# A change to a kernel

A Trainium2 kernel in raw Bass. Each change is traced through the code before it is run; then its result is given, and at the end why.

## The inputs

From the reference program:

~~~python
D_MODEL = 2048
BATCH = 1
SEQ = 256
DEPTH = 1
FOX_HEADS = 8
FOX_HEAD_DIM = 128
FOX_WIDTH = FOX_HEADS * FOX_HEAD_DIM
ATTN_BLOCK = 128
MLSTM_HEADS = 4
MLSTM_QK_DIM = 128
MLSTM_V_DIM = 256
MLSTM_QK_WIDTH = MLSTM_HEADS * MLSTM_QK_DIM
MLSTM_V_WIDTH = MLSTM_HEADS * MLSTM_V_DIM
MLSTM_CONV = 4
MLSTM_CHUNK = 128
MIX_WIDTH = FOX_WIDTH + MLSTM_V_WIDTH
IN_SPLITS = (FOX_WIDTH, FOX_WIDTH, FOX_WIDTH, FOX_HEADS, MLSTM_QK_WIDTH, MLSTM_QK_WIDTH, MLSTM_V_WIDTH, MLSTM_HEADS, MLSTM_HEADS, MLSTM_V_WIDTH)
IN_WIDTH = 3 * FOX_WIDTH + FOX_HEADS + 2 * MLSTM_QK_WIDTH + 2 * MLSTM_V_WIDTH + 2 * MLSTM_HEADS
PEER_HEADS = 8
PEER_KEY_DIM = 256
PEER_N_KEYS = 128
PEER_TOPK = 16
PEER_N_EXPERTS = PEER_N_KEYS * PEER_N_KEYS
PEER_TOKEN_BLOCK = 128
NORM_EPS = 1e-6
MEM_LEN = 256
RMS_EPS = 1e-6
DN_HEAD_DIM = 128
DN_WIDTH = D_MODEL // 2
DN_HEADS = DN_WIDTH // DN_HEAD_DIM
DN_CONV = 4
DN_CHUNK = 64
RW_HEAD_DIM = 64
RW_WIDTH = D_MODEL - DN_WIDTH
RW_DECAY_LORA = 64
def setup_inputs(seed=0):
    out = dict(first_inputs(seed))
    for name, value in second_inputs(seed + 1).items():
        if name != "x":
            out[name + "_2"] = value
    return out
def setup_inputs(seed=0):
    import zlib
    import numpy as np
    out = dict(_drawn_inputs(seed))
    spreads = {}
    factors = {'mlstm_conv_b': 3.554,
     'mlstm_i_bias': 8.0,
     'mix_norm_w_2': 2.85,
     'dn_norm_w_2': 7.809,
     'rw_w2_2': 8.0,
     'rw_a0_2': 3.142,
     'rw_a2_2': 3.395,
     'rw_k_k_2': 4.561,
     'rw_k_a_2': 3.991,
     'rw_ln_w_2': 21.824,
     'rw_ln_b_2': 23.434,
     'xa_norm_w_2': 8.0,
     'mem_norm_w_2': 8.0,
     'ffn_norm_w_2': 12.386,
     'final_norm_w_2': 21.137}
    for name, (base, spread) in spreads.items():
        noise = np.random.default_rng([zlib.crc32(name.encode()), seed]).standard_normal(out[name].shape)
        drawn = base * np.exp(spread * noise) if base else spread * noise
        out[name] = jnp.asarray(drawn.astype(out[name].dtype))
    for name, factor in factors.items():
        out[name] = (out[name] * factor).astype(out[name].dtype)
    return out
~~~

## The kernel

This version passes the check below. Parts that the changes do not touch are left out, as marked.

~~~python
from contextlib import ExitStack
import numpy as np
import concourse.bass as bass
from concourse import mybir
F32 = mybir.dt.float32
F22 = mybir.dt.float32r
U32 = mybir.dt.uint32
I32 = mybir.dt.int32
ALU = mybir.AluOpType
ACT = mybir.ActivationFunctionType
AX = mybir.AxisListType
P = 128
T = 256
NT = T // P
D = 2048
KT = D // P
BLK = 512
EPS = 1e-6
NEG = -1e30
FH, MH, MV = 8, 4, 256
# ... lines 21 to 26 stand in the diff
DECAY = float(np.exp(-0.5))
STREAM = [("win", 12), ("wout", 4), ("wq", 4), ("peer", 2 * EB), ("dn", 8), ("small", 1), ("rw", 6),
          ("out2", 4), ("xk", 1), ("xv", 1), ("xq", 1), ("xo", 1), ("ffn", 2 * FB)]
SLOT0, _n = {}, 0
for _name, _groups in STREAM:
    SLOT0[_name] = _n
# ... lines 33 to 36 left out
UNIT0, DVE0, ACT0 = {}, {}, {}
_u, _d, _a = 0, 2, 2
for _name, _units, _dv, _ac in UNITS:
    UNIT0[_name], DVE0[_name], ACT0[_name] = _u, _d, _a
# ... lines 41 to 76 left out
class Own:
    def __init__(self, eng, order):
        self.eng, self.order, self.n = eng, order, {}
    def tell(self, ins, sem):
        self.n[id(sem)] = self.n.get(id(sem), 0) + 1
        ins.then_inc(sem, 1)
    def done(self, ins, sem=None):
        sem = self.order if sem is None else sem
        self.tell(ins, sem)
        self.eng.wait_ge(sem, self.n[id(sem)])
def build(nc, a, out):
    ctx = ExitStack()
    with ctx:
        base = nc.sbuf_base + (-nc.sbuf_base) % 32
        ctx.enter_context(nc.sbuf_tensor("all", [P, 53184 + 8], F32))
        def sb(name, off, cols, dt=F32):
# ... lines 93 to 99 left out
        ring = [sb(f"ring{i}", 4096 + 2048 * i, 4 * BLK)[:, :].rearrange("p (k n) -> p k n", k=4) for i in range(4)]
        CT = sb("constants", 12288, 3912)
        AR0 = 16200
        AR = sb("arena", AR0, 36984)
        ID, ONES, IOTA, SM = CT[:, 0:128], CT[:, 128:256], CT[:, 256:384], CT[:, 384:704]
# ... lines 105 to 107 left out
        WGH, WGL = half_words("w_gates", AR0 + 31008, 256)
        AH = [sb(f"act_high{i}", AR0 + 28672 + 2048 * i, 1024, F22) for i in range(2)]
# ... lines 110 to 116 stand in the diff
            def __missing__(self, name):
                if name in STEP:
                    return self[STEP[name][0]]
                self[name] = ctx.enter_context(nc.semaphore(name))
                return self[name]
# ... lines 122 to 127 stand in the diff
            n = int(np.prod(dims))
            assert off + n <= 36984
            v = AR[:, off:off + n]
            if len(dims) == 2:
                v = v.rearrange("p (a b) -> p a b", a=dims[0])
            if len(dims) == 3:
                v = v.rearrange("p (a b c) -> p a b c", a=dims[0], b=dims[1])
            if len(dims) == 4:
                v = v.rearrange("p (a b c d) -> p a b c d", a=dims[0], b=dims[1], c=dims[2])
            return v
        def bc(ap, n):
            return ap.unsqueeze(len(ap.shape)).broadcast_to([*ap.shape, n])
        def rep(ap, n):
            return ap.unsqueeze(1).broadcast_to([ap.shape[0], n, *ap.shape[1:]])
# ... lines 142 to 211 left out
        SF = av(34048, NT, PH, TOPK)
# ... lines 213 to 215 left out
        SEL = av(35072, 2, NT, P)
        IF = av(35584, NT, 16, TOPK)
        GS = av(36096, 4, NT, PH)
        GA = av(36160, NT, P)
        OH = av(20480, P, TOPK)
# ... lines 221 to 233 stand in the diff
        YT = av(8192, KT, T)
        LW = av(32816, T + 1)
# ... lines 236 to 293 left out
        def flat(ap):
            n = len(ap.shape)
            if n == 3:
                return ap.rearrange("p a b -> p (a b)")
            if n == 4:
                return ap.rearrange("p a b c -> p (a b c)")
            return ap
        def stage2_loads(sp, slots, two_layer):
# ... lines 302 to 305 left out
            for t in range(NT):
                sp.wait_ge(ev["final"], t + 1)
                sp.dma_start(out[t * P:(t + 1) * P, :], X[:, t, :]).then_inc(ev["stored"], 16)
            sp.wait_ge(ev["stored"], 16 * NT)
        @block.sync
        def _(sp):
            def slots(name, base, groups, rows=None, width=2048):
                w = a[name]
                def one(i, s, n):
                    if not isinstance(n, int) or n >= 4:
                        sp.wait_ge(ev["split_low"], n - 3)
                    src = w[bass.ds(4 * i + s, 1)].rearrange("a p b -> (a p) b")
                    sp.dma_start(flat(ring[s])[:, 0:width], src).then_inc(slot_full[s], 16)
# ... lines 319 to 331 left out
            def two_layer(first, second, base, blocks):
                u, v = a[first], a[second]
                def four(w, i, n):
                    for s in range(4):
# ... lines 336 to 370 stand in the diff
            sp.dma_start(ROW, a["rows"].partition_broadcast(P)).then_inc(ev["consts1"], 16)
            sp.dma_start(flat(WG), a["w_gates"]).then_inc(ev["consts1"], 16)
            slots("win", SLOT0["win"], 12)
            slots("wout", SLOT0["wout"], 4)
# ... lines 375 to 381 stand in the diff
                nc.gpsimd.tensor_tensor(AOFS[c][:, q], At[:, 4 * q:4 * q + 4, :],
                                        level.broadcast_to([P, 4, P]), ALU.mult).then_inc(ev["inv_off"], 1)
            for l in range(1, 7):
                for q in range(4):
# ... lines 386 to 391 stand in the diff
            pool.wait_ge(ev["norm_root"], 4)
# ... lines 393 to 411 left out
        def _(pool):
# ... lines 413 to 438 left out
            o.done(nc.gpsimd.memset(COL16[:, 15:16], 1.0))
# ... lines 440 to 445 stand in the diff
            o.done(nc.scalar.activation(TM[:, 0:2, :], TM[:, 0:2, :], ACT.Exp, scale=-1.0))
# ... lines 447 to 463 left out
        def two_act(act, name, blocks, func, high):
            base = SLOT0[name]
            h = PQ[:, 0:2, :].rearrange("p a b -> p (a b)")
            gated = ev[name + "_gated"]
            def hidden(used_by):
                act.wait_ge(used, used_by)
                nc.scalar.activation(HID, h, func).then_inc(ev[name + "_acted"], 1)
            def hidden_high(b, par):
                act.wait_ge(gated, b + 1)
                nc.scalar.copy(AH[par][:, :], HID).then_inc(ev[name + "_high"], 1)
            def block(n, b, par):
                for s in range(4):
                    high(n + s, s)
                high(n + 4, 0)
                high(n + 5, 1)
                hidden(n + 4)
# ... lines 480 to 491 stand in the diff
                for par in range(2):
                    block(16 * i + (base + 4 + 8 * par), 2 * i + (1 + par), 1 - par)
# ... lines 494 to 499 stand in the diff
                    act.nop().then_inc(ev["inv_m1_out"], 1)
            with act.Fori(1, 7, 1) as l:
# ... lines 502 to 507 left out
        def stage2_act(act, o, half, freed, sums, high, highs, split_rows):
# ... lines 509 to 543 left out
            act.wait_ge(ev["dve_free"], DVE0["dn"] + 8)
            o.tell(nc.scalar.activation(ZT[:, 0, :], ZT[:, 0, :], ACT.Silu), ev["z_silu"])
            act.wait_ge(used, SLOT0["out2"])
# ... lines 547 to 621 left out
        def rw_act(act, o, hf, half, freed):
# ... lines 623 to 626 left out
            for n, (dst, bias) in enumerate(((LDX, "w0"), (AA, "a0"), (GATE, None))):
                act.wait_ge(ev["lora_mm"], 3 * hf + n + 1)
                for j in range(J):
                    b = 2 * (n % 2) + j // 2
                    src = PQ[:, b, (j % 2) * T:(j % 2 + 1) * T]
# ... lines 632 to 638 left out
            for n in range(9):
                act.wait_ge(ev["decay_arg"], 9 * hf + n + 1)
                cols = slice(0, 1024) if n < 3 else slice(512 * ((n + 1) % 2), 512 * ((n + 1) % 2 + 1))
# ... lines 642 to 659 left out
        def _(act):
# ... lines 661 to 666 left out
            def high(n, s, w=2048):
                act.wait_ge(slot_full[s], 4 * n + (16 - 4 * s))
                if not isinstance(n, int) or n >= 2:
                    act.wait_ge(used, n - 1)
                nc.scalar.copy(WH[s % 2][:, 0:w], flat(ring[s])[:, 0:w]).then_inc(ev["split_high"], 1)
            def highs(name, j, slots, w=2048):
                for s in slots:
                    high(SLOT0[name] + 4 * j + s, s, w)
# ... lines 675 to 748 left out
            for j in range(4):
                if j < 3:
                    highs("wq", j + 1, (0, 1))
                ps = half("wq", j)
# ... lines 753 to 776 stand in the diff
            o.done(v.tensor_tensor(RC, GT[:, :, 8:12], B, ALU.subtract))
            o.done(v.tensor_tensor(DGM.rearrange("p c h s -> p (c h) s"), rep(ID, 8),
# ... lines 779 to 817 left out
            dve.wait_ge(o.order, o.n[id(o.order)])
# ... lines 819 to 823 left out
            for c in range(NT):
                for h in range(MH):
# ... lines 826 to 846 stand in the diff
            o.done(v.tensor_scalar(PA.bitcast(U32), PFU, 4, None, ALU.logical_shift_right))
            o.done(v.tensor_scalar(PB.bitcast(U32), PFU, 15, None, ALU.bitwise_and))
            o.done(v.tensor_copy(flat(PA), flat(PA.bitcast(U32))))
            o.done(v.tensor_copy(flat(PB), flat(PB.bitcast(U32))))
            i16 = IF.rearrange("p t (h q) k -> p t h q k", q=2)
            for t in range(NT):
# ... lines 853 to 865 stand in the diff
            o.done(v.tensor_tensor(GA.rearrange("p t (h k) -> p (t h) k", k=TOPK), SF.rearrange("p t h k -> p (t h) k"),
                                   bc(GS[:, 2].rearrange("p t h -> p (t h)"), TOPK), ALU.mult), ev["gate_ready"])
            dve.wait_ge(*nth("hk_turned", 1))
# ... lines 869 to 898 stand in the diff
            def add(nb, done, before):
                dve.wait_ge(used, done)
                if nb == 0:
                    dve.wait_ge(ev["dve_free"], before)
                cols = slice(BLK * nb, BLK * (nb + 1))
                v.tensor_tensor(X[:, :, cols], X[:, :, cols], PP[:, (UNIT0[name] + nb) % 2],
                                ALU.add).then_inc(ev["dve_free"], 1)
            def block(n, b, i, par, before, first=False):
# ... lines 907 to 918 left out
                low(n + 6, 2)
                hidden_low(b, par)
# ... lines 921 to 929 stand in the diff
            with dve.Fori(0, blocks // 2 - 1, 1) as i:
                for par in range(2):
# ... lines 932 to 944 left out
            dve.wait_ge(ev["dve_free"], d0 + 4 * blocks)
            o.n[id(ev["dve_free"])] = d0 + 4 * blocks
        def inverse_dve(dve, o, v, c, A, At, Ti, Tt, ready):
            for q in range(4):
# ... lines 949 to 953 left out
                v.tensor_tensor(Tt[:, m, :], rep(ID, 4), Tt[:, m, :], ALU.subtract).then_inc(ev["inv_new"], 1)
            dve.wait_ge(ev["inv_new"], 28 * c + 4)
            with dve.Fori(1, 7, 1) as l:
                def update(q):
# ... lines 958 to 961 left out
                    v.tensor_tensor(Tt[:, m, :], Tt[:, m, :], PP[:, q % 2, 0, :].rearrange("p (m j) -> p m j", m=4),
                                    ALU.subtract).then_inc(ev["inv_new"], 1)
# ... lines 964 to 966 left out
        def stage2_dve(dve, o, v, half, freed, turn_out, turn_out_y, scale_rows, add_pair, low, lows):
# ... lines 968 to 980 left out
            def conv(j, tap):
                c = 4 * (j % 2)
                if tap == 0:
                    dve.wait_ge(ev["dve_free"], DVE0["dn"] + j + 1)
# ... lines 985 to 1276 left out
        def _(dve):
# ... lines 1278 to 1284 left out
            def low(n, s, w=2048):
                dve.wait_ge(ev["split_high"], n + 1)
                v.tensor_tensor(WL[s % 2][:, 0:w], flat(ring[s])[:, 0:w], WH[s % 2][:, 0:w].bitcast(F32),
                                ALU.subtract).then_inc(ev["split_low"], 1)
            def lows(name, j, slots, w=2048):
                for s in slots:
                    low(SLOT0[name] + 4 * j + s, s, w)
            def turn_out(i, weights):
                first = turn_out.rows
# ... lines 1294 to 1324 left out
            def add_pair(name, j):
                dve.wait_ge(used, SLOT0[name] + 4 * (j + 1))
                cols = slice(BLK * j, BLK * (j + 1))
# ... lines 1328 to 1439 left out
            for j in range(4):
                if j < 3:
                    lows("wq", j + 1, (0, 1))
                ps = half("wq", j)
# ... lines 1444 to 1459 stand in the diff
            pe.wait_ge(ev["fox_out"], FH)
# ... lines 1461 to 1494 left out
        def passes(mm, out, stat, mov, start, stop):
            mm(out, stat[0], mov[0], start=start, stop=False, skip_group_check=True)
            mm(out, stat[0], mov[1], start=False, stop=False, skip_group_check=True)
            return mm(out, stat[1], mov[0], start=False, stop=stop, skip_group_check=True)
        def weights(s):
            return [w[s % 2][:, :].rearrange("p (k n) -> p k n", k=4) for w in (WH, WL)]
        def second(pe, mm, name, buf, n, d):
            for nb in range(4):
                pe.wait_ge(ev["dve_free"], d + nb)
                pe.wait_ge(ev["split_low"], n + (nb + 1))
                w = weights(nb)
                for t in range(NT):
                    for k in range(4):
                        c = slice(k * T + t * P, k * T + (t + 1) * P)
# ... lines 1509 to 1534 stand in the diff
                    first_layer(pe, mm, hid, 16 * i + (base + 4 + 8 * par))
                    pe.wait_ge(ready, 2 * i + (par + 1))
                    second(pe, mm, name, (AH[par], AL[par]), 16 * i + (base + 8 + 8 * par), 8 * i + (DVE0[name] - 1 + 4 * par))
            pe.wait_ge(acted, blocks - 1)
            first_layer(pe, mm, hid, base + 8 * blocks - 12)
            for b in (blocks - 2, blocks - 1):
                pe.wait_ge(ready, b + 1)
                n = base + 8 * blocks - (8 if b == blocks - 2 else 4)
                second(pe, mm, name, (AH[b % 2], AL[b % 2]), n, DVE0[name] - 1 + 4 * b)
        def inverse_pe(pe, mm, c, Ti, Tt):
            if c == 0:
                for _ in range(2):
                    pe.nop().then_inc(ev["inv_m1"], 1)
                    pe.nop().then_inc(ev["inv_t"], 1)
            with pe.Fori(1, 7, 1) as l:
                def first(q):
# ... lines 1551 to 1573 left out
        def stage2_pe(pe, mm, product, turn):
# ... lines 1575 to 1578 left out
            pair = PP[:, UNIT0["small"] % 2]
            pe.wait_ge(ev["dve_free"], DVE0["small"] - 1)
            pe.wait_ge(ev["act_free"], ACT0["small"] - 1)
            for s in range(4):
                w = [x[s % 2][:, 0:4 * 272].rearrange("p (k n) -> p k n", k=4) for x in (WH, WL)]
                pe.wait_ge(ev["split_low"], SLOT0["small"] + s + 1)
                for k in range(4):
                    kt = 4 * s + k
# ... lines 1587 to 1707 left out
        def rw_pe(pe, mm, product, hf):
# ... lines 1709 to 1740 left out
            for m in range(16):
                t, j, e = m // 8, (m % 8) // 2, m % 2
                rows = slice(64 * e, 64 * e + 64)
# ... lines 1744 to 1796 left out
        def _(pe):
            o = Own(pe, ev["pe_order"])
            mm = nc.tensor.matmul
            def group(name, j, pair, feat):
# ... lines 1801 to 1803 left out
                for s in range(4):
                    pe.wait_ge(ev["split_low"], 4 * j + (SLOT0[name] + s + 1))
                    w = weights(s)
                    for k in range(4):
                        kt = 4 * s + k
# ... lines 1809 to 1830 left out
            def turn(tiles=16, src=SCN):
                e = ev["rows_out"] if tiles == 16 else ev["y_out"]
                out0 = turn.out if tiles == 16 else 0
                for t in range(NT):
                    pe.wait_ge(ev["tp_scaled"], turn.rows + 1)
                    turn.rows += 1
                    for g in range(tiles // 4):
                        if t == 1:
                            pe.wait_ge(e, out0 + g + 1)
                        for n in range(4):
                            kt = 4 * g + n
# ... lines 1842 to 1868 left out
            pe.wait_ge(ev["dve_free"], 2 + 12)
# ... lines 1870 to 1900 left out
            pe.wait_ge(ev["act_free"], ACT0["peer"])
            pe.wait_ge(ev["dve_free"], DVE0["peer"])
            for n in range(8):
                t, g = n // 4, n % 4
                if t == 1:
                    pe.wait_ge(*nth("scores_out", n - 3))
                for m in range(4):
                    hq = 4 * g + m
# ... lines 1909 to 1935 stand in the diff
    return w.reshape(k // BLK, 4, P, n // BLK, BLK).transpose(3, 0, 2, 1, 4).reshape(-1, P, 4 * BLK)
def second_of(w):
# ... lines 1938 to 2000 left out
~~~

## The check

Each version is built for the chip and then run in the instruction-level simulator with its race detector on. The run must end, and the outputs must be finite and agree with the reference within bounds. A version can fail by a data race, a semaphore race, a deadlock, NaN or inf, wrong values, a read of memory that it has not written, or a refusal by the build. The simulator fills memory that was never written with NaN and refuses most reads of bytes that still belong to an earlier tile.

## Change 1, to the kernel above

~~~diff
--- before.py
+++ after.py
@@ -21,6 +21,9 @@
 PH, NK, TOPK = 8, 128, 16
 EB = NK // 4
 FB = 4 * D // BLK
+NSEL, NG = 8, 8
+TG = T // NG
+NU = NSEL + NG + 1
 DH = 8
 QK_SCALE = float(P) ** -0.5
 RW_EPS = 64e-5
@@ -110,7 +113,8 @@
         AL = [sb(f"act_low{i}", AR0 + 29696 + 2048 * i, 1024, F22) for i in range(2)]
         PP = ctx.enter_context(nc.psum_tensor("pairs", [P, 2, 2, BLK], F32))
         PQ = ctx.enter_context(nc.psum_tensor("quad", [P, 4, BLK], F32))
-        g_dram = nc.dram_tensor("gates_spilled", [4, P, P * 64], F32, kind="Internal").ap()
+        g_dram = nc.dram_tensor("gates_spilled", [NG, P, P * TG], F32, kind="Internal").ap()
+        h_dram = nc.dram_tensor("hidden_spilled", [NU, P, 1024], F32, kind="Internal").ap()
         X = X_[:, :].rearrange("p (t d) -> p t d", t=NT)
         XTH, XTL = (x[:, :].rearrange("p (k t) -> p k t", k=KT) for x in (XTH_, XTL_))
         class Signals(dict):
@@ -122,6 +126,11 @@
         ev = Signals()
         def nth(name, n):
             return ev[name], STEP[name][1] + n
+        U0 = SLOT0["peer"]
+        def u_slot(b):
+            return U0 + 4 * b if isinstance(b, int) and b < NU else U0 + 4 * NU + 4 * (NU - 1) + 8 * (b - NU)
+        def v_slot(b):
+            return U0 + 4 * NU + 4 * b if isinstance(b, int) and b < NU - 1 else u_slot(b + 1) + 4
         used = ev["weights_used"]
         slot_full = [ev[f"slot_full{i}"] for i in range(4)]
         def av(off, *dims):
@@ -221,13 +230,15 @@
         OH2 = av(22528, P, TOPK)
         IO32 = SM[:, 32:160].bitcast(I32)
         CW = av(24576, NT, PH, 256)
-        GST = [av(8192, P, 64), av(16384, P, 64)]
-        A0 = av(24576, 2, 4, P)
-        B0 = av(25600, 2, 4, P)
-        HKT = av(26624, 3 * T)
+        GST = [av(20480, P, TG), av(24576, P, TG)]
+        A0 = av(28672, 2, 4, P)
+        B0 = av(29696, 2, 4, P)
+        HKT = av(30720, 3 * T)
+        STAGE = [av(16384, 1024), av(17408, 1024)]
         HK = HKT.rearrange("p (w t) -> p w t", w=3)
-        GBK = [av(32768 + 1024 * i, 4, 4, 64) for i in range(2)]
-        HID = av(34816, 1024)
+        GBK = [av(32768 + 1024 * i, NG, 4, TG) for i in range(2)]
+        HIDB = [av(34816 + 1024 * i, 1024) for i in range(2)]
+        HID = HIDB[0]
         CIN = av(16384, 8, T + 3)
         QKV = av(18456, 24, T)
         ZT = av(24600, NT, DH * P)
@@ -336,35 +347,61 @@
                         sp.wait_ge(ev["split_low"], n + s - 3)
                         src = w[bass.ds(4 * i + s, 1)].rearrange("a p b -> (a p) b")
                         sp.dma_start(flat(ring[s]), src).then_inc(slot_full[s], 16)
-                def gates(b, i, par):
-                    src = g_dram[:, :, bass.ds(256 * b, 256)].rearrange("q p n -> p q n")
-                    sp.dma_start(GBK[par].rearrange("p q j t -> p q (j t)"), src).then_inc(ev[f"gates_in{par}"], 16)
                 four(u, 0, base)
                 four(u, 1, base + 4)
-                if first == "pu":
-                    rows = lambda q: GST[q % 2].rearrange("p j t -> p (j t)")
-                    for q in range(3):
-                        sp.wait_ge(ev["bank_empty"], 2 + 16 * (q + 1))
-                        sp.dma_start(g_dram[q], rows(q)).then_inc(ev[f"gates_stored{q % 2}"], 16)
-                    sp.wait_ge(ev["bank_empty"], 2 + 16 * 4)
-                    sp.dma_start(g_dram[3, :, 0:512], rows(3)[:, 0:512]).then_inc(ev["gates_first"], 16)
-                    sp.wait_ge(ev["gates_stored0"], 32)
-                    sp.wait_ge(ev["gates_stored1"], 16)
-                    sp.wait_ge(ev["gates_first"], 16)
-                    gates(0, 0, 0)
-                    gates(1, 0, 1)
-                    sp.dma_start(g_dram[3, :, 512:64 * P], rows(3)[:, 512:64 * P]).then_inc(ev["gates_stored1"], 16)
                 with sp.Fori(0, blocks // 2 - 1, 1) as i:
                     for par in range(2):
                         b = 2 * i + par
                         four(v, b, base + 8 + 16 * i + 8 * par)
                         four(u, b + 2, base + 12 + 16 * i + 8 * par)
-                        if first == "pu":
-                            sp.wait_ge(ev["gates_stored1"], 32)
-                            sp.wait_ge(ev["peer_gated"], b + 1)
-                            gates(b + 2, 0, par)
                 four(v, blocks - 2, base + 8 * blocks - 8)
                 four(v, blocks - 1, base + 8 * blocks - 4)
+            def peer_loads():
+                def four(w, i, n):
+                    for s in range(4):
+                        sp.wait_ge(ev["split_low"], n + s - 3)
+                        src = a[w][bass.ds(4 * i + s, 1)].rearrange("a p b -> (a p) b")
+                        sp.dma_start(flat(ring[s]), src).then_inc(slot_full[s], 16)
+                def gates(b, par):
+                    src = g_dram[:, :, bass.ds(4 * TG * b, 4 * TG)].rearrange("q p n -> p q n")
+                    sp.dma_start(GBK[par].rearrange("p q j t -> p q (j t)"), src).then_inc(ev[f"gates_in{par}"], 16)
+                def next_gates(b, par):
+                    sp.wait_ge(ev["peer_gated"], b + 1)
+                    gates(b + 2, par)
+                for b in range(NSEL + 1):
+                    four("pu", b, u_slot(b))
+                for q in range(NG):
+                    four("pu", NSEL + 1 + q, u_slot(NSEL + 1 + q))
+                    sp.wait_ge(ev["bank_empty"], 2 + (T // 4 // NG) * (q + 1))
+                    rows = GST[q % 2].rearrange("p j t -> p (j t)")
+                    if q < NG - 1:
+                        sp.dma_start(g_dram[q], rows).then_inc(ev[f"gates_stored{q % 2}"], 16)
+                    else:
+                        sp.dma_start(g_dram[q, :, 0:8 * TG], rows[:, 0:8 * TG]).then_inc(ev["gates_first"], 16)
+                sp.wait_ge(ev["gates_stored0"], 16 * NG // 2)
+                sp.wait_ge(ev["gates_stored1"], 16 * (NG // 2 - 1))
+                sp.wait_ge(ev["gates_first"], 16)
+                gates(0, 0)
+                gates(1, 1)
+                sp.dma_start(g_dram[NG - 1, :, 8 * TG:P * TG], rows[:, 8 * TG:P * TG]).then_inc(ev["gates_stored1"], 16)
+                four("pv", 0, v_slot(0))
+                sp.wait_ge(ev["gates_stored1"], 16 * NG // 2)
+                with sp.Fori(0, (NU - 1) // 2 - 1, 1) as i:
+                    for par in range(2):
+                        four("pv", 2 * i + (1 + par), 8 * i + (v_slot(0) + 4 + 4 * par))
+                        next_gates(2 * i + par, par)
+                four("pv", NU - 2, v_slot(NU - 2))
+                next_gates(NU - 3, (NU - 3) % 2)
+                n = u_slot(NU)
+                four("pu", NU, n)
+                next_gates(NU - 2, (NU - 2) % 2)
+                four("pv", NU - 1, n + 4)
+                with sp.Fori(0, (EB - NU - 1) // 2, 1) as i:
+                    for par in range(2):
+                        four("pu", 2 * i + (NU + 1 + par), 16 * i + (n + 8 + 8 * par))
+                        next_gates(2 * i + (NU - 1 + par), (NU - 1 + par) % 2)
+                        four("pv", 2 * i + (NU + par), 16 * i + (n + 12 + 8 * par))
+                four("pv", EB - 1, U0 + 8 * EB - 4)
             for t in range(NT):
                 sp.dma_start(X[:, t, :], a["x"][t * P:(t + 1) * P, :]).then_inc(ev["x_loaded"], 16)
             sp.dma_start(COL1, a["cols1"]).then_inc(ev["consts1"], 16)
@@ -375,7 +412,7 @@
             slots("wq", SLOT0["wq"], 4)
             sp.wait_ge(ev["tp_scaled"], 6)
             sp.dma_start(flat(KEYS), a["keys"]).then_inc(ev["keys_in"], 16)
-            two_layer("pu", "pv", SLOT0["peer"], EB)
+            peer_loads()
             stage2_loads(sp, slots, two_layer)
         def inverse_pool(pool, c, At):
             def between(q, level):
@@ -386,6 +423,17 @@
                     if l >= 2:
                         pool.wait_ge(ev["inv_m1"], 4 * l + (24 * c - 5 + q))
                     between(q, LVA[:, l:l + 1, :])
+        def peer_pool(pool):
+            par = lambda b: b % 2
+            for b in range(NU):
+                pool.wait_ge(ev["peer_acted"], b + 1)
+                pool.dma_start(h_dram[b], STAGE[par(b)]).then_inc(ev[f"hidden_stored{par(b)}"], 16)
+            pool.wait_ge(*nth("hk_ready", 1))
+            for b in range(NU):
+                pool.wait_ge(ev[f"hidden_stored{par(b)}"], 16 * (b // 2 + 1))
+                if b >= 2:
+                    pool.wait_ge(ev["peer_ready"], b - 1)
+                pool.dma_start(HIDB[par(b)], h_dram[b]).then_inc(ev[f"hidden_in{par(b)}"], 16)
         def stage2_pool(pool, o):
             pool.wait_ge(ev["peer_ready"], EB)
             pool.dma_start(FNW, a["fnw1"].partition_broadcast(P)).then_inc(ev["fnw_in"], 16)
@@ -440,6 +488,7 @@
             o.done(nc.gpsimd.memset(MQK[:, :, 0:3], 0.0))
             o.done(nc.gpsimd.memset(MV1[:, :, :, MV:MV + 1], 1.0))
             masks()
+            peer_pool(pool)
             stage2_pool(pool, o)
         def gates_act(act, o):
             act.wait_ge(*nth("gate_abs", 1))
@@ -480,12 +529,8 @@
                 high(n + 6, 2)
                 hidden_high(b, par)
                 high(n + 7, 3)
-            if name == "peer":
-                act.wait_ge(ev["rows_used"], T // 4 + 2)
-                act.wait_ge(ev["gates_stored0"], 32)
-            if name != "peer":
-                high(base + 2, 2)
-                high(base + 3, 3)
+            high(base + 2, 2)
+            high(base + 3, 3)
             hidden(base + 4)
             hidden_high(0, 0)
             with act.Fori(0, blocks // 2 - 1, 1) as i:
@@ -494,6 +539,79 @@
             block(base + 8 * blocks - 12, blocks - 1, 1)
             for s in range(4):
                 high(base + 8 * blocks - 4 + s, s)
+        def peer_act(act, o, high):
+            pair = lambda b: PP[:, b % 2].rearrange("p a b -> p (a b)")
+            def spilled(b):
+                act.wait_ge(used, u_slot(b) + 4)
+                if b >= 2:
+                    act.wait_ge(ev[f"hidden_stored{b % 2}"], 16 * (b // 2))
+                nc.scalar.activation(STAGE[b % 2], pair(b), ACT.Gelu).then_inc(ev["peer_acted"], 1)
+            def hidden(n, b, par):
+                act.wait_ge(used, n)
+                nc.scalar.activation(HIDB[par], PQ[:, 0:2, :].rearrange("p a b -> p (a b)"), ACT.Gelu
+                                     ).then_inc(ev["peer_acted"], 1)
+            def hidden_high(b, par):
+                act.wait_ge(ev["peer_gated"], b + 1)
+                nc.scalar.copy(AH[par][:, :], HIDB[par]).then_inc(ev["peer_high"], 1)
+            def seconds(n, b, par):
+                high(n + 2, 2)
+                hidden_high(b + 1, 1 - par)
+                high(n + 3, 3)
+                high(n + 4, 0)
+                high(n + 5, 1)
+            def both(n, b, par, last=False):
+                high(n + 2, 2)
+                high(n + 3, 3)
+                high(n + 4, 0)
+                high(n + 5, 1)
+                hidden(n + 4, b + 1, 1 - par)
+                high(n + 6, 2)
+                hidden_high(b + 1, 1 - par)
+                high(n + 7, 3)
+                high(n + 8, 0)
+                high(n + 9, 1)
+            for k in range(2, 4 * NSEL + 1):
+                high(U0 + k, k % 4)
+                if k % 4 == 1:
+                    spilled(k // 4 - 1)
+                if k == 25:
+                    act.wait_ge(*nth("gate_arg", 1))
+                    o.tell(nc.scalar.activation(flat(SF), flat(SF), ACT.Exp), ev["gate_exp"])
+            for _ in range(2):
+                act.nop().then_inc(ev["bank_empty"], 1)
+            for q in range(NG):
+                gview = GST[q % 2].rearrange("p j t -> p t j")
+                if q >= 2:
+                    act.wait_ge(ev[f"gates_stored{q % 2}"], 16 * (q // 2))
+                for k in range(8):
+                    act.wait_ge(ev["rows_used"], 8 * q + k + 3)
+                    nc.scalar.copy(gview[:, 4 * k:4 * k + 4, :],
+                                   PQ[:, 2 + k % 2, :].rearrange("p (t j) -> p t j", t=4)).then_inc(ev["bank_empty"], 1)
+                    if k % 2 == 1:
+                        n = 4 * (NSEL + q) + k // 2 + 1
+                        high(U0 + n, n % 4)
+                    if k == 3:
+                        spilled(NSEL + q - 1)
+            n = v_slot(0)
+            high(n - 3, 1)
+            spilled(NU - 2)
+            high(n - 2, 2)
+            high(n - 1, 3)
+            hidden_high(0, 0)
+            high(n, 0)
+            high(n + 1, 1)
+            spilled(NU - 1)
+            with act.Fori(0, (NU - 1) // 2, 1) as i:
+                for par in range(2):
+                    seconds(8 * i + (n + 4 * par), 2 * i + par, par)
+            n, b = u_slot(NU), NU - 1
+            both(n, b, b % 2)
+            with act.Fori(0, (EB - NU - 1) // 2, 1) as i:
+                for par in range(2):
+                    both(16 * i + (n + 8 + 8 * par), 2 * i + (b + 1 + par), (b + 1 + par) % 2)
+            n = U0 + 8 * EB - 4
+            high(n + 2, 2)
+            high(n + 3, 3)
         def inverse_act(act, c):
             if c == 0:
                 for _ in range(2):
@@ -753,24 +871,12 @@
                 freed(nc.scalar.copy(flat(PQT[:, 4 * j + 2:4 * j + 4, :]), ps))
                 if j < 3:
                     highs("wq", j + 1, (2, 3))
+            high(U0, 0)
+            high(U0 + 1, 1)
             for n in range(8):
                 act.wait_ge(*nth("scores_mm", n + 1))
                 o.tell(nc.scalar.copy(flat(SC)[:, BLK * n:BLK * (n + 1)], PQ[:, n % 4, :]), ev["scores_out"])
-            highs("peer", 0, range(4))
-            act.wait_ge(*nth("gate_arg", 1))
-            o.tell(nc.scalar.activation(flat(SF), flat(SF), ACT.Exp), ev["gate_exp"])
-            for _ in range(2):
-                act.nop().then_inc(ev["bank_empty"], 1)
-            for q in range(4):
-                gview = GST[q % 2].rearrange("p j t -> p t j")
-                if q >= 2:
-                    act.wait_ge(ev[f"gates_stored{q % 2}"], 16)
-                with act.Fori(0, 8, 1) as i:
-                    for b in range(2):
-                        act.wait_ge(ev["rows_used"], 2 * i + (16 * q + b + 3))
-                        nc.scalar.copy(gview[:, bass.ds(8 * i + 4 * b, 4), :],
-                                       PQ[:, 2 + b, :].rearrange("p (t j) -> p t j", t=4)).then_inc(ev["bank_empty"], 1)
-            two_act(act, "peer", EB, ACT.Gelu, high)
+            peer_act(act, o, high)
             stage2_act(act, o, half, freed, sums, high, highs, split_rows)
         def mlstm_dve(dve, o, v):
             B = CS[:, 0:2, 12:16]
@@ -826,21 +932,28 @@
                     ins = v.scalar_tensor_tensor(MIX[:, c, 1024 + MV * h:1024 + MV * (h + 1)], NUM[:, c, h, 0:MV],
                                                  MREC[:, c, h:h + 1], MO[:, c, MV * h:MV * (h + 1)], ALU.mult, ALU.mult)
                 o.tell(ins, ev["mix_ready"])
-        def select_dve(dve, o, v, lows):
+        def select_dve(dve, o, v, low):
+            slot = iter(range(4 * NSEL))
+            def more():
+                k = next(slot, None)
+                if k is not None:
+                    low(U0 + k, k % 4)
+            more()
+            more()
             dve.wait_ge(*nth("scores_out", 8))
             I16U, PFU = I16.bitcast(U32), PF.bitcast(U32)
             rows = [(SC[:, t, n, :], SW[:, t, n, :], S16[:, t, n, :], I16U[:, t, n, :]) for t in range(NT) for n in range(16)]
-            top16(o, v, rows)
-            lows("peer", 0, range(2))
+            top16(o, v, rows, more, 16)
             o.done(v.tensor_copy(flat(IF), flat(I16U)))
             s16 = S16.rearrange("p t (h q) k -> p t h q k", q=2)
             for t in range(NT):
                 for h in range(PH):
                     ins = v.tensor_tensor(CD[:, t, h, :].rearrange("p (a b) -> p a b", a=TOPK), bc(s16[:, t, h, 0, :], TOPK),
                                           rep(s16[:, t, h, 1, :], TOPK), ALU.add)
+                more()
             o.done(ins)
             rows = [(CD[:, t, h, :], CW[:, t, h, :], SF[:, t, h, :], PFU[:, t, h, :]) for t in range(NT) for h in range(PH)]
-            top16(o, v, rows)
+            top16(o, v, rows, more, 8)
             o.done(v.tensor_copy(GS[:, 0], SF[:, :, :, 0]))
             o.done(v.tensor_tensor(SF.rearrange("p t h k -> p (t h) k"), SF.rearrange("p t h k -> p (t h) k"),
                                    bc(GS[:, 0].rearrange("p t h -> p (t h)"), TOPK), ALU.subtract), ev["gate_arg"])
@@ -853,13 +966,13 @@
                 for q, place in ((0, PA), (1, PB)):
                     o.done(v.tensor_tensor(OH, bc(place[:, t].rearrange("p h k -> p (h k)"), TOPK), rep(IOTA[:, 0:TOPK], P),
                                            ALU.is_equal))
+                    more()
                     for h in range(PH):
                         ins = v.tensor_tensor(OH2[:, TOPK * h:TOPK * (h + 1), :], OH[:, TOPK * h:TOPK * (h + 1), :],
                                               rep(i16[:, t, h, q, :], TOPK), ALU.mult)
                     o.done(ins)
                     o.done(v.tensor_reduce(SEL[:, q, t, :], OH2, AX.X, ALU.add), ev["sel_ready"])
-                if t == 0:
-                    lows("peer", 0, (2, 3))
+                    more()
             dve.wait_ge(*nth("gate_exp", 1))
             o.done(v.tensor_reduce(GS[:, 1], SF, AX.X, ALU.add))
             o.done(v.reciprocal(GS[:, 2], GS[:, 1]))
@@ -869,30 +982,107 @@
             o.tell(v.tensor_copy(HKT[:, 0:512], PQ[:, 2, :]), o.order)
             dve.wait_ge(o.order, o.n[id(o.order)])
             o.done(v.tensor_copy(HKT[:, 512:768], PQ[:, 3, 0:256]), ev["hk_ready"])
-        def top16(o, v, rows):
+        def top16(o, v, rows, more, every):
             def wave(make):
-                for r in rows:
+                for n, r in enumerate(rows):
                     ins = make(*r)
+                    if n % every == every - 1:
+                        more()
                 o.done(ins)
             wave(lambda s, w, top, idx: v.max(top[:, 0:8], s))
             wave(lambda s, w, top, idx: v.max_index(idx[:, 0:8], top[:, 0:8], s))
             wave(lambda s, w, top, idx: v.match_replace(w, top[:, 0:8], s, -3e38))
             wave(lambda s, w, top, idx: v.max(top[:, 8:16], w))
             wave(lambda s, w, top, idx: v.max_index(idx[:, 8:16], top[:, 8:16], w))
+        def peer_dve(dve, o, v, low):
+            d0 = DVE0["peer"]
+            def gate(b, par, came):
+                dve.wait_ge(ev[f"gates_in{par}"], came)
+                hid = HIDB[par].rearrange("p (j q t) -> p j q t", j=4, q=NG)
+                g = GBK[par].rearrange("p q j t -> p j q t")
+                for j in range(4):
+                    ins = v.tensor_tensor(hid[:, j], hid[:, j], g[:, j], ALU.mult)
+                ins.then_inc(ev["peer_gated"], 1)
+            def hidden_low(b, par):
+                dve.wait_ge(ev["peer_high"], b + 1)
+                v.tensor_tensor(AL[par][:, :], HIDB[par], AH[par][:, :].bitcast(F32), ALU.subtract
+                                ).then_inc(ev["peer_ready"], 1)
+            def add(nb, done, before):
+                dve.wait_ge(used, done)
+                if nb == 0:
+                    dve.wait_ge(ev["dve_free"], before)
+                cols = slice(BLK * nb, BLK * (nb + 1))
+                v.tensor_tensor(X[:, :, cols], X[:, :, cols], PP[:, (UNIT0["peer"] + nb) % 2],
+                                ALU.add).then_inc(ev["dve_free"], 1)
+            def seconds(n, b, par, came, before):
+                low(n + 1, 1)
+                dve.wait_ge(ev[f"hidden_in{1 - par}"], came)
+                gate(b + 1, 1 - par, came)
+                add(0, n + 1, before)
+                low(n + 2, 2)
+                hidden_low(b + 1, 1 - par)
+                add(1, n + 2, None)
+                low(n + 3, 3)
+                add(2, n + 3, None)
+                low(n + 4, 0)
+                add(3, n + 4, None)
+            def both(n, b, par, came, before):
+                for k in range(1, 6):
+                    low(n + k, k % 4)
+                dve.wait_ge(ev["peer_acted"], b + 2)
+                gate(b + 1, 1 - par, came)
+                add(0, n + 5, before)
+                low(n + 6, 2)
+                hidden_low(b + 1, 1 - par)
+                add(1, n + 6, None)
+                low(n + 7, 3)
+                add(2, n + 7, None)
+                low(n + 8, 0)
+                add(3, n + 8, None)
+            with dve.Fori(0, NG, 1) as i:
+                for s in range(4):
+                    for b in range(2):
+                        k = 2 * s + b
+                        dve.wait_ge(ev["rows_used"], 8 * i + (k + 1))
+                        for t in range(4):
+                            at_ = TG * i + (4 * k + t)
+                            ins = v.tensor_scalar(A0[:, b, t, :], IOTA, HK[:, 0, bass.ds(at_, 1)],
+                                                  HK[:, 2, bass.ds(at_, 1)], ALU.is_equal, ALU.mult)
+                        v.tensor_tensor(B0[:, b], rep(IOTA, 4), bc(HK[:, 1, bass.ds(TG * i + 4 * k, 4)], P),
+                                        ALU.is_equal).then_inc(ev["onehots"], 1)
+                    low(4 * i + (U0 + 4 * NSEL + s), s)
+            n = v_slot(0)
+            for s in range(4):
+                low(n - 4 + s, s)
+            dve.wait_ge(ev["hidden_in0"], 16)
+            gate(0, 0, 16)
+            hidden_low(0, 0)
+            low(n, 0)
+            with dve.Fori(0, (NU - 1) // 2, 1) as i:
+                for par in range(2):
+                    seconds(8 * i + (n + 4 * par), 2 * i + par, par, 16 * i + (16 + 16 * par), 8 * i + (d0 + 4 * par))
+            n, b = u_slot(NU), NU - 1
+            both(n, b, b % 2, 16 * ((b + 1) // 2) + 16, d0 + 4 * b)
+            with dve.Fori(0, (EB - NU - 1) // 2, 1) as i:
+                for par in range(2):
+                    both(16 * i + (n + 8 + 8 * par), 2 * i + (b + 1 + par), (b + 1 + par) % 2,
+                         16 * i + (16 * ((b + 2 + par) // 2) + 16), 8 * i + (d0 + 4 * (b + 1 + par)))
+            n = U0 + 8 * EB - 4
+            low(n + 1, 1)
+            add(0, n + 1, d0 + 4 * (EB - 1))
+            low(n + 2, 2)
+            add(1, n + 2, None)
+            low(n + 3, 3)
+            add(2, n + 3, None)
+            add(3, n + 4, None)
+            dve.wait_ge(ev["dve_free"], d0 + 4 * EB)
+            o.n[id(ev["dve_free"])] = d0 + 4 * EB
         def two_dve(dve, o, v, name, blocks, low):
             base = SLOT0[name]
             gated = ev[name + "_gated"]
             def gate(b, i, par):
                 dve.wait_ge(ev[name + "_acted"], b + 1)
-                if name == "peer":
-                    dve.wait_ge(ev[f"gates_in{par}"], 16 * i + 16)
-                    hid = HID.rearrange("p (j q t) -> p j q t", j=4, q=4)
-                    g = GBK[par].rearrange("p q j t -> p j q t")
-                    for j in range(4):
-                        ins = v.tensor_tensor(hid[:, j], hid[:, j], g[:, j], ALU.mult)
-                else:
-                    ins = v.tensor_tensor(HID, HID, HID, ALU.mult)
-                ins.then_inc(gated, 1)
+                v.tensor_tensor(HID, HID, HID, ALU.mult).then_inc(gated, 1)
             def hidden_low(b, par):
                 dve.wait_ge(ev[name + "_high"], b + 1)
                 v.tensor_tensor(AL[par][:, :], HID, AH[par][:, :].bitcast(F32), ALU.subtract).then_inc(ev[name + "_ready"], 1)
@@ -921,9 +1111,8 @@
                 add(1, n + 6, None)
                 low(n + 7, 3)
             d0 = DVE0[name]
-            if name != "peer":
-                low(base + 2, 2)
-                low(base + 3, 3)
+            low(base + 2, 2)
+            low(base + 3, 3)
             gate(0, 0, 0)
             hidden_low(0, 0)
             block(base + 4, 1, 0, 1, d0, first=True)
@@ -1444,16 +1633,8 @@
                 freed(v.tensor_copy(flat(PQT[:, 4 * j:4 * j + 2, :]), ps))
                 if j < 3:
                     lows("wq", j + 1, (2, 3))
-            select_dve(dve, o, v, lows)
-            with dve.Fori(0, T // 8, 1) as i:
-                for b in range(2):
-                    dve.wait_ge(ev["rows_used"], 2 * i + b + 1)
-                    for t in range(4):
-                        ins = v.tensor_scalar(A0[:, b, t, :], IOTA, HK[:, 0, bass.ds(8 * i + (4 * b + t), 1)],
-                                              HK[:, 2, bass.ds(8 * i + (4 * b + t), 1)], ALU.is_equal, ALU.mult)
-                    v.tensor_tensor(B0[:, b], rep(IOTA, 4), bc(HK[:, 1, bass.ds(8 * i + 4 * b, 4)], P),
-                                    ALU.is_equal).then_inc(ev["onehots"], 1)
-            two_dve(dve, o, v, "peer", EB, low)
+            select_dve(dve, o, v, low)
+            peer_dve(dve, o, v, low)
             stage2_dve(dve, o, v, half, freed, turn_out, turn_out_y, scale_rows, add_pair, low, lows)
         def mlstm_pe(pe, mm):
             pe.wait_ge(*nth("m_diag", 1))
@@ -1509,26 +1690,77 @@
                         ins = passes(mm, PP[:, (UNIT0[name] + nb) % 2, t, :], [x[:, c] for x in buf],
                                      [x[:, k, :] for x in w], k == 0, k == 3)
                 ins.then_inc(used, 1)
+        def first_slot(pe, mm, pair, n, s):
+            pe.wait_ge(ev["split_low"], n + (s + 1))
+            w = weights(s)
+            for k in range(4):
+                kt = 4 * s + k
+                for m in range(4):
+                    ins = passes(mm, pair[:, m // 2, (m % 2) * T:(m % 2 + 1) * T],
+                                 [x[:, k, m * P:(m + 1) * P] for x in w], [XTH[:, kt, :], XTL[:, kt, :]],
+                                 kt == 0 and m % 2 == 0, kt == KT - 1)
+            ins.then_inc(used, 1)
         def first_layer(pe, mm, pair, n):
             for s in range(4):
-                pe.wait_ge(ev["split_low"], n + (s + 1))
-                w = weights(s)
-                for k in range(4):
-                    kt = 4 * s + k
-                    for m in range(4):
-                        ins = passes(mm, pair[:, m // 2, (m % 2) * T:(m % 2 + 1) * T],
-                                     [x[:, k, m * P:(m + 1) * P] for x in w], [XTH[:, kt, :], XTL[:, kt, :]],
-                                     kt == 0 and m % 2 == 0, kt == KT - 1)
-                ins.then_inc(used, 1)
+                first_slot(pe, mm, pair, n, s)
+        def peer_pe(pe, mm):
+            d0, acted, ready = DVE0["peer"] - 1, ev["peer_acted"], ev["peer_ready"]
+            hid = PQ[:, 0:2, :]
+            for b in range(NSEL):
+                if b >= 2:
+                    pe.wait_ge(acted, b - 1)
+                first_layer(pe, mm, PP[:, b % 2], u_slot(b))
+            pe.wait_ge(*nth("scores_out", 8))
+            pe.wait_ge(*nth("sel_ready", 4))
+            pe.wait_ge(*nth("gate_ready", 1))
+            for q in range(2):
+                for t in range(NT):
+                    nc.tensor.transpose(PQ[:, 2, q * T + t * P:q * T + (t + 1) * P], SEL[:, q, t, :], ID)
+            for t in range(NT):
+                ins = nc.tensor.transpose(PQ[:, 3, t * P:(t + 1) * P], GA[:, t, :], ID)
+            ins.then_inc(ev["hk_turned"], 1)
+            pe.wait_ge(*nth("hk_ready", 1))
+            for _ in range(2):
+                pe.nop().then_inc(ev["rows_used"], 1)
+            with pe.Fori(0, NG // 2, 1) as i:
+                for par in range(2):
+                    pe.wait_ge(acted, 2 * i + (NSEL + par - 1))
+                    for s in range(4):
+                        for b in range(2):
+                            k = 8 * par + 2 * s + b
+                            pe.wait_ge(ev["onehots"], 16 * i + (k + 1))
+                            pe.wait_ge(ev["bank_empty"], 16 * i + (k + 1))
+                            for t in range(4):
+                                ins = mm(PQ[:, 2 + b, t * P:(t + 1) * P], A0[:, b, t, :], B0[:, b, t, :], start=True, stop=True)
+                            ins.then_inc(ev["rows_used"], 1)
+                        first_slot(pe, mm, PP[:, (NSEL + par) % 2], 8 * i + (U0 + 4 * NSEL + 4 * par), s)
+            pe.wait_ge(acted, NU - 2)
+            first_layer(pe, mm, PP[:, (NU - 1) % 2], u_slot(NU - 1))
+            pe.wait_ge(acted, NU)
+            pe.wait_ge(ev["bank_empty"], T // 4 + 2)
+            n = v_slot(0)
+            with pe.Fori(0, (NU - 1) // 2, 1) as i:
+                for par in range(2):
+                    pe.wait_ge(ready, 2 * i + (par + 1))
+                    second(pe, mm, "peer", (AH[par], AL[par]), 8 * i + (n + 4 * par), 8 * i + (d0 + 4 * par))
+            def both(n, b, par, d):
+                pe.wait_ge(acted, b + 1)
+                first_layer(pe, mm, hid, n)
+                pe.wait_ge(ready, b + 1)
+                second(pe, mm, "peer", (AH[par], AL[par]), n + 4, d)
+            n, b = u_slot(NU), NU - 1
+            both(n, b, b % 2, d0 + 4 * b)
+            with pe.Fori(0, (EB - NU - 1) // 2, 1) as i:
+                for par in range(2):
+                    both(16 * i + (n + 8 + 8 * par), 2 * i + (b + 1 + par), (b + 1 + par) % 2, 8 * i + (d0 + 4 * (b + 1 + par)))
+            pe.wait_ge(ready, EB)
+            second(pe, mm, "peer", (AH[(EB - 1) % 2], AL[(EB - 1) % 2]), U0 + 8 * EB - 4, d0 + 4 * (EB - 1))
         def two_pe(pe, mm, name, blocks):
             base, acted, ready = SLOT0[name], ev[name + "_acted"], ev[name + "_ready"]
             hid = PQ[:, 0:2, :]
-            if name == "peer":
-                pe.wait_ge(ev["bank_empty"], T // 4 + 2)
             pe.wait_ge(ev["act_free"], ACT0[name])
             pe.wait_ge(ev["dve_free"], DVE0[name])
-            if name != "peer":
-                first_layer(pe, mm, hid, base)
+            first_layer(pe, mm, hid, base)
             with pe.Fori(0, blocks // 2 - 1, 1) as i:
                 for par in range(2):
                     pe.wait_ge(acted, 2 * i + (par + 1))
@@ -1909,27 +2141,7 @@
                     ins = mm(PQ[:, g, m * P:(m + 1) * P], PQT[:, hq, t * P:(t + 1) * P], KEYS[:, hq % 2, :],
                              start=True, stop=True)
                 ins.then_inc(ev["scores_mm"], 1)
-            pe.wait_ge(*nth("scores_out", 8))
-            first_layer(pe, mm, PQ[:, 0:2, :], SLOT0["peer"])
-            pe.wait_ge(*nth("sel_ready", 4))
-            pe.wait_ge(*nth("gate_ready", 1))
-            for q in range(2):
-                for t in range(NT):
-                    nc.tensor.transpose(PQ[:, 2, q * T + t * P:q * T + (t + 1) * P], SEL[:, q, t, :], ID)
-            for t in range(NT):
-                ins = nc.tensor.transpose(PQ[:, 3, t * P:(t + 1) * P], GA[:, t, :], ID)
-            ins.then_inc(ev["hk_turned"], 1)
-            pe.wait_ge(*nth("hk_ready", 1))
-            for _ in range(2):
-                pe.nop().then_inc(ev["rows_used"], 1)
-            with pe.Fori(0, T // 8, 1) as i:
-                for b in range(2):
-                    pe.wait_ge(ev["onehots"], 2 * i + b + 1)
-                    pe.wait_ge(ev["bank_empty"], 2 * i + b + 1)
-                    for t in range(4):
-                        ins = mm(PQ[:, 2 + b, t * P:(t + 1) * P], A0[:, b, t, :], B0[:, b, t, :], start=True, stop=True)
-                    ins.then_inc(ev["rows_used"], 1)
-            two_pe(pe, mm, "peer", EB)
+            peer_pe(pe, mm)
             stage2_pe(pe, mm, product, turn)
 def rows_of(w):
     k, n = w.shape
~~~

### Trace

1. Diff in order.
 - Constants: NSEL=NG=8, TG=32, NU=17.
 - DRAM: g_dram becomes [8, P, 4096]; h_dram is new, [17, P, 1024].
 - New u_slot/v_slot indices for ring slots.
 - Arena: GST 20480/24576, A0 28672, B0 29696, HKT 30720, STAGE 16384/17408, GBK reshaped, HIDB 34816/35840.
 - SP: gate traffic leaves two_layer; peer_loads is added.
 - Pool: peer_pool stores and reloads hidden blocks (hidden_stored0/1, hidden_in0/1).
 - ACT: the peer branch of two_act is gone and peer_act is added (peer_acted, peer_high, bank_empty, split_high).
 - DVE: select_dve interleaves lows through more(); peer_dve is added.
 - PE: first_slot is split out; peer_pe uses PP pairs for blocks 0..16.

2. Slot numbers. EB = 128//4 = 32. u0..u16 take U0+0..67. v_slot(0)=U0+68 and v_slot(15)=u_slot(16)... is not the branch taken: b=15 is below NU-1=16, so it is U0+128. u_slot(17)=U0+132, v_slot(16)=U0+136, u_slot(31)=U0+244, v_slot(30)=U0+248. The last block uses `U0 + 8 * EB - 4` = U0+252. The SP order u0..u16, v0..v15, u17, v16, ..., u31, v30, v31 fills 256 slots exactly once.

3. Do the lows in select_dve reach 32? Calls to more(): 2 at the top; first top16 has 32 rows, every 16, five waves, 10; the CD loop 2; second top16 has 16 rows, every 8, 10; the place loop calls twice per q, four (t, q) pairs, 8. The sum is 32. PE block 7 needs split_low U0+32, so `hk_turned` is reachable.

4. First eight blocks. ACT runs slots 2..32, with spilled(0) at k=5 and spilled(6) at k=29. PE block 2 waits acted 1 and block 7 waits acted 6; both are produced by spills that need blocks 0..5 used and, from block 2 on, the store of block b-2. high(n) waits used n-1, so WH and WL of slot n-2 are free. The exp at k=25 needs gate_arg, which DVE reaches after 24 lows (slots 0..23). high(24) waits used U0+23, available once slots 0..22 are lowered. Nothing cycles here.

5. Round q=0 of the gates. PE makes index 0 and 1 after onehots 1, 2 and bank_empty 1, 2 (two nops), then slot 32. DVE lowers slot 32 after those onehots; ACT already did high 32. ACT k=1 does high 33 (used U0+32, slot 31), k=3 high 34 (used U0+33) then spilled(7), k=5 high 35, k=7 high 36. PE slot 35 needs low 35, after onehots 6 and 7. Copy k waits rows_used k+3, meaning index k plus two nops. PE block 9 waits acted 8, given by spilled(7).

6. Middle round q=3 and last q=7. q=3: ACT waits gates_stored1 >= 16, the store of q=1; SP issued it before loading u11. SP needs split_low U0+48 for the last slot of u12, which DVE round 3 supplies. q=7: high 61..64 and spilled(14). SP loads u16, waits bank_empty 66, stores the first 256 columns, then waits stored0 64 (q=0,2,4,6), stored1 48 (q=1,3,5) and gates_first 16. gates(0) reads columns 0:128 and gates(1) 128:256, both within those 256 columns.

7. Memory reuse. Does HIDB overwrite SEL (35072), IF, GS or GA? The reload waits `hk_ready`, after the transposes that read SEL and GA. Does AH0 overwrite A0 (28672)? AH0 waits peer_gated, behind gates_in0, behind all bank_empty, hence all PE reads of A0. HKT against AH1 at 30720 has the same chain plus DVE order. STAGE at 16384 is written during selection; the arena names in lines 142 to 211 are left out, so that overlap is not decided.

8. hidden_stored par: spilled(b+2) waits the store of b at its full count, so two stores on one semaphore are never in flight together; the Trainium skill's DMA page warns that with two DMAs in flight on one semaphore a wait for 16·(k+1) can pass before DMA k has landed, and that case is absent. A reload of b>=2 waits peer_ready b-1, after block b-2 was consumed.

9. Transition from spilling to reloading. Pool, in program order:
 `for b in range(NU): pool.wait_ge(ev["peer_acted"], b + 1)` and a store, for b=0..16. Only after that loop comes `pool.dma_start(HIDB[par(b)], h_dram[b])`. So the first reload stands behind peer_acted >= 17.
 Who makes peer_acted 17? Spills 0..6 give 7, rounds q=0..7 spill 7..14 giving 15, `spilled(NU - 2)` is block 15 giving 16, and `spilled(NU - 1)` gives 17.

10. ACT order after the rounds: `high(n - 3, 1)`, `spilled(NU - 2)`, `high(n - 2, 2)`, `high(n - 1, 3)`, `hidden_high(0, 0)`, `high(n, 0)`, `high(n + 1, 1)`, `spilled(NU - 1)`. hidden_high(0, 0) begins with `act.wait_ge(ev["peer_gated"], b + 1)`, that is peer_gated >= 1, with peer_acted at 16.

11. Who makes peer_gated 1? Only DVE's gate. DVE first runs lows 64..67, then `dve.wait_ge(ev["hidden_in0"], 16)`, then gate(0, 0, 16). hidden_in0 is raised only by Pool's reloads, first by that of block 0. That reload waits for Pool's store of block 16, which waits peer_acted 17.
 The cycle: ACT waits peer_gated 1; DVE waits hidden_in0 16; Pool waits peer_acted 17; only ACT, past its wait, supplies that.

12. Can anything break the cycle? Could another instruction raise peer_acted? The other producer is hidden(), first called in both(), later on ACT. two_act is no longer called for peer. Could ACT pass the wait? The wait is in its own stream, ahead of the spill; the skill's PSUM page calls the ScalarE queue strict FIFO. Could Pool issue the load early? Its loops are plain Python, unrolled in that order, and the wait stands in the same stream. PE meanwhile finishes block 16 (it needs acted 15 and low 67), then waits acted 17 too. SP loads v0 and continues into v1, where `four` waits split_low U0+69, the lowering of slot 68; that stands after gate(0) on DVE.

13. Remaining places, briefly. seconds in trip 0: came = 16 for block 1 in hidden_in1, 32 for block 2 in hidden_in0, consistent with b//2+1 loads. both() for block 17 wants gates_in1 16*9 = 144, nine odd gate loads (1..17), consistent. These are reached only after the blocked point.

14. Weighing. The cycle of step 11 involves no timing: every schedule reaches it with peer_acted at 16. The only earlier concern is STAGE against the unprinted layout, which no printed line turns into a fault. The forecast is a hang at the handover from spilling to reloading.

Verdict before the run: it deadlocks (chance of passing: 3 in 100).

### Result

The version deadlocked.

~~~text
DeadlockException: Deadlock detected!
simulate(): machine quiescent with 6 timeline(s) still parked — deadlock:
  Core 0: DVE waits for PL, PL waits for ACT, ACT waits for DVE.
  The program has branches, so an instruction said to be still to come may never run.
  Core 0: DVE is stuck at I-5110 (EventSemaphore, just before kernel.py:1004): hidden_in0 (Sem126) is 0 and must be >= 16. PL I-1206 (DMACopy, kernel.py:436) would add 16, but comes 2 instructions after I-1203, where PL is stuck; 8 more instructions would add to it.
  Core 0: PL is stuck at I-1203 (DMACopy, kernel.py:430): peer_acted (Sem122) is 16 and must be >= 17. ACT I-2250 (Activation, kernel.py:548) would add 1, but comes 6 instructions after I-2241, where ACT is stuck; 3 more instructions would add to it.
  Core 0: ACT is stuck at I-2241 (TensorCopy, kernel.py:555): peer_gated (Sem116) is 0 and must be >= 1. DVE I-5114 (TensorTensor, kernel.py:1004) would add 1, but comes 4 instructions after I-5110, where DVE is stuck; 5 more instructions would add to it.
  Core 0: SP is stuck at I-17379 (FusedRegOps, just before kernel.py:364): split_low (Sem107) is 148 and must be >= 149. DVE I-5118 (TensorTensor, kernel.py:1476) would add 1, but comes 6 instructions after I-5110, where DVE is stuck; 159 more instructions would add to it.
  Core 0: PE is stuck at I-11429 (EventSemaphore, just after kernel.py:1679): peer_acted (Sem122) is 16 and must be >= 17. ACT I-2250 (Activation, kernel.py:548) would add 1, but comes 6 instructions after I-2241, where ACT is stuck; 3 more instructions would add to it.
~~~

## Trying a fix

Step 11 found it: hidden_in0 0 of 16 on DVE, peer_acted 16 of 17 on Pool and peer_gated 0 of 1 on ACT close the cycle. SP and PE follow. `spilled(NU - 1)` must precede `hidden_high(0, 0)`; moving it keeps Pool's stores-then-reloads order.

~~~diff
--- before.py
+++ after.py
@@ -598,8 +598,8 @@
             high(n - 2, 2)
             high(n - 1, 3)
+            spilled(NU - 1)
             hidden_high(0, 0)
             high(n, 0)
             high(n + 1, 1)
-            spilled(NU - 1)
             with act.Fori(0, (NU - 1) // 2, 1) as i:
                 for par in range(2):
~~~

Block 16 needs only slots U0+64 to U0+67, high after `high(n - 1, 3)` and lowered before DVE waits. PE then reaches used U0+68, so peer_acted becomes 17 and Pool reloads block 0. The recounted gate and hidden counts agree through block 31. The remaining risk is the arena: STAGE, B0 and HKT may overlap tensors in left-out lines, and values after the handover have not yet been checked. A pass is likely. Chance of passing: 82 in 100.

The patched version passed the check.

The run confirms that moving `spilled(NU - 1)` cures the cycle; it was not run on a chip. Two words of the try are too strong. "Must" ignores Pool: by the printed waits, reloading block 0 before the store of block 16 would also break this cycle. "Needs only slots" omits `pe.wait_ge(acted, NU - 2)` and the stored block 14.

## Why change 1 failed

A wait holds everything behind it in its own stream, so a producer may not wait for a result whose making still needs its later work. The rule comes from the code and the message.

Before the change, `hidden` and `gate` worked on HID in place. The gate that ACT awaited also waited for SP's load of the gates, but of ACT's work it needed only what ACT had already issued, and no Pool reload stood between them.

No timing enters, so a chip would hang too (not run).

The trace in hindsight. The forecast of a deadlock was right. Steps 9 to 11 decided it, and the waits that step 12 gives for SP and PE match the message as well. Step 7 left the STAGE overlap open because the arena names are left out. The repair moves one write of `STAGE[0]` but leaves both STAGE buffers where they were, and the patched version passed, so the simulator found no conflict there; this settles nothing about the chip. The counts of step 13, which the first run never reached, are unchanged in the patched version and held when it ran through them.

To carry over. When a change spills blocks through one queue and reloads them through the same queue, check that no reload stands behind a store whose data the producer makes only after that reload has been consumed. The same check serves any stream in which a wait stands ahead of work that the awaited result needs.
